# A change to a kernel

A Trainium2 kernel in raw Bass. Each change is traced through the code before it is run; then its result is given, and at the end why.

## The inputs

From the reference program:

~~~python
D_MODEL = 1024
BATCH = 1
SEQ = 256
DEPTH = 1
N_BRANCH = 4
BRANCH_W = D_MODEL // 2
DN_HEADS = 4
DN_DK = BRANCH_W // DN_HEADS
DN_DV = BRANCH_W // DN_HEADS
DN_CHUNK = 64
CONV_W = 4
GM_GROUPS = 4
GM_CH = BRANCH_W // GM_GROUPS
GM_CHUNK = 128
SW_HEADS = 8
SW_KV_HEADS = 2
SW_HD = BRANCH_W // SW_HEADS
SW_WINDOW = 128
SW_BLOCK = 128
MEM_LEN = 256
XM_HEADS = 4
XM_HD = BRANCH_W // XM_HEADS
EPS = 1e-6
NEG_INF = -1e30
IN_SPLITS = [
    3 * BRANCH_W,
    BRANCH_W,
    DN_HEADS,
    DN_HEADS,
    2 * BRANCH_W,
    BRANCH_W,
    SW_HEADS * SW_HD,
    SW_KV_HEADS * SW_HD,
    SW_KV_HEADS * SW_HD,
    BRANCH_W,
    XM_HEADS * XM_HD,
    BRANCH_W,
    N_BRANCH * D_MODEL,
]
D_IN = sum(IN_SPLITS)
DEPTH_2 = 2
N_MIXERS = 2
RMS_EPS = 1e-6
FFN_HIDDEN = 2816
Q_BLOCK = 128
NEG = -1e30
MLA_HEADS = 16
MLA_Q_LORA = 384
MLA_KV_LORA = 256
MLA_NOPE = 64
MLA_ROPE = 32
MLA_V = 64
ROPE_THETA = 10000.0
NSA_HEADS = 16
NSA_GROUPS = 4
NSA_QK = 64
NSA_V = 64
def setup_inputs(seed=0):
    out = dict(first_inputs(seed))
    for name, value in second_inputs(seed + 1).items():
        if name != "x":
            out[name + "_2"] = value
    return out
def setup_inputs(seed=0):
    import zlib
    import numpy as np
    out = dict(_drawn_inputs(seed))
    spreads = {}
    factors = {'norm_mem': 5.956,
     'sinks': 6.086,
     'ffn_norm_a_2': 8.0,
     'mix_norm_2': 8.0,
     'ffn_norm_b_2': 8.0,
     'final_norm_2': 32.648,
     'mla_q_norm_2': 8.0,
     'mla_kv_norm_2': 8.0,
     'nsa_cmp_pos_k_2': 22.44,
     'nsa_cmp_pos_v_2': 30.912,
     'rel_bias_2': 4.884}
    for name, (base, spread) in spreads.items():
        noise = np.random.default_rng([zlib.crc32(name.encode()), seed]).standard_normal(out[name].shape)
        drawn = base * np.exp(spread * noise) if base else spread * noise
        out[name] = __import__('jax').numpy.asarray(drawn.astype(out[name].dtype))
    for name, factor in factors.items():
        out[name] = (out[name] * factor).astype(out[name].dtype)
    return out
~~~

## The kernel

This version passes the check below. Parts that the changes do not touch are left out, as marked.

~~~python
import numpy as np
from contextlib import ExitStack
import concourse.bass as bass
from concourse import mybir
F32 = mybir.dt.float32
F32R = mybir.dt.float32r
ALU = mybir.AluOpType
ACT = mybir.ActivationFunctionType
AX = mybir.AxisListType
P = 128
S = 256
TT = S // P
D = 1024
KC = D // P
TW = 2048
CW = TW // KC
SLOTS = 3
# ... lines 18 to 23 left out
DN_H = 4
# ... lines 25 to 32 left out
PAIRS = TT * DN_H
# ... lines 34 to 82 left out
LEVELS = 7
# ... lines 84 to 90 left out
def constants():
# ... lines 92 to 108 left out
    level = np.zeros((P, LEVELS, P), np.float32)
# ... lines 110 to 122 left out
def lay_out(a):
# ... lines 124 to 144 left out
    for j in range(2):
        rows = slice(512 * j, 512 * j + 512)
# ... lines 147 to 175 left out
    last = np.concatenate([win_m[:, 512:640], np.zeros((D, 64), np.float32), rope, rope[:, 16:],
                           rope[:, :16]], axis=1)
# ... lines 178 to 202 left out
    con, level, hot = constants()
# ... lines 204 to 220 left out
def build(nc, A, out):
    ctx = ExitStack()
    with ctx:
# ... lines 224 to 228 left out
        high = [sb(f"high{i}", [P, TW + 32], F32R) for i in range(SLOTS)]
        low = [sb(f"low{i}", [P, TW + 32], F32R) for i in range(SLOTS)]
# ... lines 231 to 238 left out
        SCR = 14336
# ... lines 240 to 248 left out
        scr = sb("scr", [P, SCR])
# ... lines 250 to 259 left out
        ps = [ctx.enter_context(nc.psum_tensor(f"ps{i}", [P, 512], F32)) for i in range(4)]
# ... lines 261 to 273 left out
        ident, upto, ones = (c_(n, P) for n in ("ident", "upto", "ones"))
        causal, window = c_("causal", 256), c_("window", 256)
        used_small = [0]
        def tiny(w):
            used_small[0] += w
            assert used_small[0] <= 960
            return small[:, used_small[0] - w:used_small[0]]
        def r3(ap, a):
            return ap.rearrange("p (a b) -> p a b", a=a)
# ... lines 283 to 299 left out
        mls = carve(late, [("kv", 512), ("kvn", 512), ("diag", 512), ("v0", 1040)], 4352)
        mlb = carve(scr, [("sq", 1280), ("rows", 512)])
# ... lines 302 to 311 left out
        def s_(name):
            if name not in sems:
                sems[name] = ctx.enter_context(nc.semaphore(name))
            return sems[name]
        raw_here = [s_(f"raw_here{i}") for i in range(SLOTS)]
        w_high, w_low, w_used = s_("w_high"), s_("w_low"), s_("w_used")
# ... lines 318 to 328 left out
        def split_high(act, t, i=None):
# ... lines 330 to 333 left out
            nc.scalar.activation(high_of(t, slice(0, n)), raw[t % SLOTS][:, 0:n], ACT.Copy).then_inc(w_high, 1)
        def split_low(dve, t, i=None):
            dve.wait_ge(w_high, val(t + 1, by(i, SLOTS)))
            n = TW if i is not None else USED.get(PLAN[t], TW)
            nc.vector.tensor_tensor(low_of(t, slice(0, n)), raw[t % SLOTS][:, 0:n],
                                    high_of(t, slice(0, n)).bitcast(F32), ALU.subtract).then_inc(w_low, 1)
        def split_low_half(dve, t, half):
            if half == 0:
                dve.wait_ge(w_high, t + 1)
            c = slice(TW // 2 * half, TW // 2 * half + TW // 2)
            ins = nc.vector.tensor_tensor(low_of(t, c), raw[t % SLOTS][:, c], high_of(t, c).bitcast(F32),
# ... lines 345 to 351 left out
        class Chain:
            def __init__(self, eng, name):
                self.eng, self.sem, self.n = eng, s_(name), 0
# ... lines 355 to 357 left out
            def link(self, ins):
                self.mark(ins)
                self.eng.wait_ge(self.sem, self.n)
# ... lines 361 to 377 left out
        turned, turn_high, turn_low = s_("turned"), s_("turn_high"), s_("turn_low")
# ... lines 379 to 383 left out
        def pe_turn(pe, name, waits={}):
            src = TURNS[name][0]
            for b, count, chunks in turn_banks(name):
# ... lines 387 to 392 left out
                last.then_inc(turned, 1)
        def act_turn(act, name, banks=slice(None)):
            _, _, gain, high_, _ = TURNS[name]
            for b, count, chunks in turn_banks(name)[banks]:
                act.wait_ge(turned, count)
# ... lines 398 to 406 left out
        def dve_turn(dve, name, banks=slice(None)):
            _, _, gain, high_, low_ = TURNS[name]
            for b, count, chunks in turn_banks(name)[banks]:
                dve.wait_ge(turn_high, count)
                if gain is None:
                    n = len(chunks)
                    last = nc.vector.tensor_tensor(low_[:, 2 * b:2 * b + n, :], r3(turn_bank(name, b)[:, 0:256 * n], n),
                                                   high_[:, 2 * b:2 * b + n, :].bitcast(F32), ALU.subtract)
                else:
                    for c in chunks:
                        at = 256 * (c - 2 * b)
                        last = nc.vector.scalar_tensor_tensor(
                            out=low_[:, c, :], in0=ps[b][:, at:at + 256], scalar=vcol(gain, c),
                            in1=high_[:, c, :].bitcast(F32), op0=ALU.mult, op1=ALU.subtract)
# ... lines 421 to 423 left out
        x_ready = s_("x_ready")
        UPDATES = ["post", "ffn0", "mla", "ffn1", "ffn2", "nsa", "ffn3"]
        NORM_OF = {"f0": "post", "mx0": "ffn0", "f1": "mla", "f2": "ffn1", "mx1": "ffn2", "f3": "nsa",
                   "final": "ffn3"}
        PARTS = 4
        def updated(name, part=PARTS - 1):
            return PARTS * UPDATES.index(name) + part + 1
        def by_rows(name):
            return NORM_OF[name].startswith("ffn")
        NORMS = ["mem", "pre", "post", "f0", "mx0", "f1", "f2", "mx1", "f3", "final"]
        SCALED = ["pre"]
        LATE = ["f0", "mx0", "f1", "f2", "mx1", "f3"]
        SPREAD = ["mem", "f0", "f1", "f2", "mx1", "f3"]
        norm_src = {"mem": scr[:, 0:TT * D].rearrange("p (t c) -> p t c", t=TT)}
# ... lines 438 to 444 stand in the diff
        MEAN = D ** -0.5
        part_mean = {"post": tiny(TT * 2), "final": tiny(TT * 2)}
        squared, final_squared = s_("squared"), 4
        norm_sum, norm_root, norm_scaled = (s_(n) for n in ("norm_sum", "norm_root", "norm_scaled"))
# ... lines 449 to 459 left out
        def pool_norm(pool, ch, name, tiles=range(TT)):
            n = NORMS.index(name)
            for t in tiles:
                pool.wait_ge(norm_sum, TT * n + t + 1)
                ch.link(nc.gpsimd.tensor_scalar(norm_ms[name][:, t:t + 1], norm_ss[name][:, t:t + 1], 1.0 / D, EPS,
                                                ALU.mult, ALU.add))
                nc.gpsimd.tensor_tensor(norm_rs[name][:, t:t + 1], norm_ms[name][:, t:t + 1], power[:, 0:1],
                                        ALU.pow).then_inc(norm_root, 1)
        def pool_both_norms(pool, ch, name):
            n = NORMS.index(name)
            pool.wait_ge(norm_sum, TT * n + TT)
            ch.link(nc.gpsimd.tensor_scalar(norm_ms[name], norm_ss[name], 1.0 / D, EPS, ALU.mult, ALU.add))
            nc.gpsimd.tensor_tensor(norm_rs[name], norm_ms[name], power[:, 0:TT], ALU.pow).then_inc(norm_root, TT)
# ... lines 473 to 476 left out
        def pool_last_part(pool, ch, name, t, count):
            at = TT * NORMS.index(name) + t + 1
# ... lines 479 to 483 left out
            nc.gpsimd.tensor_tensor(norm_rs[name][:, t:t + 1], norm_ms[name][:, t:t + 1], power[:, 0:1], ALU.pow)\
                .then_inc(norm_root, 1)
        def root_here(eng, name, t=TT - 1):
            eng.wait_ge(norm_root, TT * NORMS.index(name) + t + 1)
        def dve_norm(dve, name):
            src = norm_src.get(name, x)
            for t in range(TT):
                root_here(dve, name, t)
                nc.vector.tensor_scalar(xs[:, t, :], src[:, t, :], norm_rs[name][:, t:t + 1], None, ALU.mult)\
                    .then_inc(norm_scaled, 1)
        def pe_norm(pe, name):
            n = SCALED.index(name)
            for t in range(TT):
                pe.wait_ge(norm_scaled, TT * n + t + 1)
                for b, _, chunks in turn_banks(name):
                    for c in chunks:
                        at = 256 * (c - 2 * b) + P * t
                        last = nc.tensor.transpose(ps[b][:, at:at + P], xs[:, t, P * c:P * c + P], ident)
# ... lines 502 to 510 stand in the diff
            return bank[:, S * (c % 2):S * (c % 2) + S]
        def late_at(name, chunk):
            return KC * LATE.index(name) + chunk + 1
        def pair_at(name, chunk):
            return PARTS * LATE.index(name) + chunk // 2 + 1
        def pe_late_turn(pe, name, t, chunks, part):
            pe.wait_ge(x_ready, updated(NORM_OF[name], part))
            for c in chunks:
                ins = nc.tensor.transpose(late_bank(name, c)[:, P * t:P * t + P], x[:, t, P * c:P * c + P], ident)
                if t == TT - 1 and c % 2:
                    ins.then_inc(late_turned, 1)
        def act_late_turn(act, name, chunks):
            for c in chunks:
                if c % 2 == 0:
                    act.wait_ge(late_turned, pair_at(name, c))
                ins = nc.scalar.activation(nth[:, c, :], late_bank(name, c), ACT.Copy, scale=vcol(LATE_GAIN[name], c))
                if c % 2:
                    ins.then_inc(late_high, 1)
        def dve_late_turn(dve, name, chunks):
            for c in chunks:
                dve.wait_ge(late_high, pair_at(name, c))
                nc.vector.scalar_tensor_tensor(out=ntl[:, c, :], in0=late_bank(name, c), scalar=vcol(LATE_GAIN[name], c),
                                               in1=nth[:, c, :].bitcast(F32), op0=ALU.mult,
                                               op1=ALU.subtract).then_inc(late_low, 1)
        def pool_late_root(pool, ch, name):
            if name in LATE:
# ... lines 537 to 560 stand in the diff
            act.wait_ge(late_spread, n + 1)
            nc.scalar.activation(root_row[:, :], root_bank(name)[:, 0:S], ACT.Copy).then_inc(late_root, 1)
        def root_row_here(eng, name):
            eng.wait_ge(late_root, SPREAD.index(name) + 1)
        root_two = root_row[:, :].unsqueeze(1).broadcast_to([P, 2, S])
# ... lines 566 to 604 left out
        def pe_plain(pe, name, kind, after=None, acts=NT_):
# ... lines 606 to 622 left out
        def half_here(eng, name):
            eng.wait_ge(half_done, HALVES.index(name) + 1)
# ... lines 625 to 650 left out
        def pe_first_feature(pe, name, norm):
# ... lines 652 to 655 left out
            def with_high(j, ks):
                for k in ks:
                    pe.wait_ge(late_high, pair_at(norm, k))
# ... lines 659 to 661 left out
            def with_low(j, ks):
                for k in ks:
                    pe.wait_ge(late_low, late_at(norm, k))
# ... lines 665 to 736 left out
        def spread(ap, n):
# ... lines 738 to 748 left out
        def pe_y(pe, name, c):
# ... lines 750 to 755 left out
            if c % 2:
                last.then_inc(turned, 1)
        def act_y(act, name, b):
            act.wait_ge(turned, y_turned(name, b))
# ... lines 760 to 929 left out
        def dve_units(dve, ch, first, n, evac, lead, sinks=False, y=None, weigh=None, splits=()):
# ... lines 931 to 961 left out
        def bc(ap, n):
            return ap.unsqueeze(2).broadcast_to([ap.shape[0], ap.shape[1], n])
# ... lines 964 to 968 left out
        def zeroed_here(eng, name):
            eng.wait_ge(zeroed, ZEROED.index(name) + 1)
        def mixer_root_here(eng, name):
            eng.wait_ge(mixer_root, MIXERS.index(name) + 1)
# ... lines 973 to 984 left out
        sw_turned = s_("sw_turned")
        sw_vt = xm["q"][:, 0:S]
        gm_loaded, gm_sum, gm_vn, gm_wmask, gm_mixed, gm_y, gm_high, gm_low = (
            s_("gm_" + n) for n in ("loaded", "sum", "vn", "wmask", "mixed", "y",
                                    "high", "low"))
        gm_ss, gm_ms, gm_rs = tiny(TT), tiny(TT), tiny(TT)
        d_ba = tiny(16)
        d_beta, d_z, d_az, d_l, d_sp, d_ea, d_g, d_egc, d_dm, d_ekd = (tiny(PAIRS) for _ in range(10))
        d_gc = tiny(16)
        d_ss, d_ms, d_rs = tiny(16), tiny(16), tiny(16)
        d_os, d_om, d_or = tiny(PAIRS), tiny(PAIRS), tiny(PAIRS)
# ... lines 996 to 1001 left out
        d_E, d_Es, d_Lm = (dn["cact"][:, 1024 * n:1024 * n + 1024] for n in range(3))
        d_L, d_A = dn["kb"], dn["qt"]
        d_Lms = [d_Lm, d_Es]
# ... lines 1005 to 1011 left out
        pair = lambda ap, n: ap[:, P * n:P * n + P]
        HALF = P // 2
        quarter = lambda ap, n: ap[:, HALF * n:HALF * n + HALF]
# ... lines 1015 to 1025 stand in the diff
        kn_ = lambda t: [tok[:, t, 4 + h, :] for h in range(DN_H)]
        qn_ = lambda t: [tok[:, t, h, :] for h in range(DN_H)]
        DN_TURNS = [
            (kn_(0), dn["kt"][:, 0:512], 0), (kn_(1), dn["kt"][:, 512:1024], 1),
            (qn_(0), dn["qt"][:, 0:512], 2), (qn_(1), dn["qt"][:, 512:1024], 3),
            ([pair(dn["kb"], h) for h in range(4)], d_kbt[:, 0:512], FREE),
            ([pair(dn["kb"], 4 + h) for h in range(4)], d_kbt[:, 512:1024], 7),
            ([pair(d_qg, h) for h in range(4)], dn["qgt"], 0),
# ... lines 1034 to 1042 left out
        def ml_evac(p, o, inv):
            return nc.vector.tensor_tensor(pair_of_heads(as3(ml["y"], TT), 2 * p - MLA0, MLA_V), o, spread(inv, MLA_V),
                                           ALU.mult)
        stack_high, stack_low = s_("stack_high"), s_("stack_low")
# ... lines 1047 to 1054 left out
        def dve_low_queries(q, j, src):
            for own, other, heads in halves_of_heads(q, j):
                last = nc.vector.tensor_tensor(heads[other], r3(src, 2)[own], heads[own].bitcast(F32), ALU.subtract)
# ... lines 1058 to 1082 left out
        def pe_ffn(pe, f, follow=None):
# ... lines 1084 to 1086 left out
            def first_gate():
# ... lines 1088 to 1094 left out
                def narrow_(j, ks):
                    for k in ks:
                        pe.wait_ge(late_high, pair_at(name, k))
                        nc.tensor.matmul(ps[4 + j][:, S:2 * S], w[1][:, k, P * j:P * j + P], nth[:, k, :],
                                         start=k == 0, stop=False, skip_group_check=True)
                def wide(j, ks):
                    for k in ks:
                        pe.wait_ge(late_low, late_at(name, k))
# ... lines 1103 to 1234 left out
        def dve_ffn(dve, f, follow=None, tail={}):
# ... lines 1236 to 1254 left out
            def rest(c, i=None):
                dve.wait_ge(ff_hhigh, val(c + 1, by(i, 1)))
                nc.vector.tensor_tensor(htl[:, :, :], r3(ff["h"], 2), hth[:, :, :].bitcast(F32), ALU.subtract)\
                    .then_inc(ff_hlow, 1)
            def update(q):
# ... lines 1260 to 1265 left out
                nc.vector.scalar_tensor_tensor(out=xo, in0=ps[2 * tt + half][:, :],
                                               scalar=half_rs[f"f{f}"][:, tt:tt + 1], in1=xo, op0=ALU.mult,
                                               op1=ALU.add).then_inc(x_ready, 1)
            split_low(dve, tb + 2)
# ... lines 1270 to 1275 stand in the diff
            hidden(n0)
            rest(n0)
            gate_sum(n0 + 1)
# ... lines 1279 to 1301 left out
            nc.vector.tensor_tensor(htl_last, r3(ff["h"], 2), hth_last.bitcast(F32), ALU.subtract).then_inc(ff_hlow, 1)
# ... lines 1303 to 1323 left out
        def pe_merged_turn(pe, half, t):
# ... lines 1325 to 1329 left out
            last.then_inc(turned, 1)
        def act_merged(act, half, t):
            act.wait_ge(turned, merged_turned(half, t))
# ... lines 1333 to 1408 left out
        def dve_merge_half(dve, n, half, turned_before=False):
# ... lines 1410 to 1417 left out
            for tt in range(TT):
# ... lines 1419 to 1421 left out
                if n > 1:
                    dve.wait_ge(mg_add, 4 * (n - 2) + 2 * half + tt + 1)
                nc.vector.tensor_tensor(mg["prod"][:, c], ps[tt][:, :], mg["sg"][:, c], ALU.mult).then_inc(mg_mul, 1)
# ... lines 1425 to 1433 stand in the diff
                eng.wait_ge(w_used, TILE[f"uq{j}"] + 1)
            else:
                eng.wait_ge(ml_q, j + 1)
        def uk_here(eng, b):
            if b == 3:
                eng.wait_ge(w_used, TILE["uk"] + 1)
            else:
# ... lines 1441 to 1447 stand in the diff
        cos_, sin_ = c_("cos", S), c_("sin", S)
        (ns_w1, ns_tbl, ns_line, ns_linec, ns_lined, ns_bias, ns_hid, ns_kc, ns_cmpd, ns_vc,
         ns_cs, ns_cm, ns_ce, ns_posed, ns_ct, ns_ctc, ns_co, ns_cy, ns_pos, ns_gt, ns_gate) = (
            s_("ns_" + n) for n in ("w1", "tbl", "line", "linec", "lined", "bias", "hid", "kc",
                                    "cmpd", "vc", "cs", "cm", "ce", "posed", "ct", "ctc", "co", "cy",
                                    "pos", "gt", "gate"))
        n_gate = tiny(TT * 48)
        n_hid = [tiny(64), tiny(64)]
        n_pos, n_kc = tiny(2), tiny(NSA_G * 2 * NCMP)
        n_mx, n_sum, n_inv, n_cg = (tiny(TT * NSA_H) for _ in range(4))
        n_ag = [tiny(2 * TT) for _ in range(2)]
        kc2 = n_kc.rearrange("p (g two n) -> p g two n", g=NSA_G, two=2)
        w2s = sb("w2s", [P, 2, 64])
        poss = r3(tiny(CMP_L), 2)
# ... lines 1462 to 1472 left out
        first_scaled, final_weighted = s_("first_scaled"), s_("final_weighted")
        final_gain = scr[:, 4096:4096 + D]
        def finished(q):
            return scr[:, 6144 + 512 * q:6656 + 512 * q]
# ... lines 1477 to 1480 left out
        def _(sp):
# ... lines 1482 to 1491 left out
            for t in range(SLOTS, 2 * SLOTS):
                sp.wait_ge(w_low, t - SLOTS + 1)
                sp.dma_start(raw[t % SLOTS][:], A["stream"][t]).then_inc(raw_here[t % SLOTS], 16)
                if t == SLOTS:
                    sp.dma_start(x[:, :, :], A["x"]).then_inc(x_here, 16)
                    sp.dma_start(con[:, CON["upto"]:NCON], A["con"][:, CON["upto"]:NCON]).then_inc(row_here, 16)
# ... lines 1498 to 1528 left out
        def _(pool):
# ... lines 1530 to 1541 left out
            pool.dma_start(xs[:, 1, 0:LEVELS * P], A["level"]).then_inc(dn_level, 16)
            pool.wait_ge(gm_sum, TT)
            ch.link(nc.gpsimd.tensor_scalar(gm_ms, gm_ss, 1.0 / BW, EPS, ALU.mult, ALU.add))
# ... lines 1545 to 1548 left out
            ch.link(nc.gpsimd.tensor_scalar(d_ms, d_ss, 1.0, EPS, ALU.mult, ALU.add))
            nc.gpsimd.tensor_tensor(d_rs, d_ms, power, ALU.pow).then_inc(mixer_root, 1)
            pool.wait_ge(dn_osum, 1)
            ch.link(nc.gpsimd.tensor_scalar(d_om, d_os, 1.0 / P, EPS, ALU.mult, ALU.add))
            nc.gpsimd.tensor_tensor(d_or, d_om, power[:, 0:PAIRS], ALU.pow).then_inc(mixer_root, 1)
# ... lines 1554 to 1564 left out
            pool.dma_start(line, nt_["line"][0:NSA_H, :]).then_inc(ns_lined, 16)
            for v in ml_v_:
                last = nc.gpsimd.memset(v[:, :, MLA_V:MLA_V + 1], 1.0)
# ... lines 1568 to 1583 stand in the diff
            pool_late_root(pool, ch, "f1")
            pool.wait_ge(x_ready, updated("mla"))
            pool.wait_ge(ns_lined, 16)
# ... lines 1587 to 1601 left out
            pool_late_root(pool, ch, "mx1")
# ... lines 1603 to 1620 left out
        def _(act):
# ... lines 1622 to 1629 left out
            act.dma_start(con[:, 0:CON["upto"]], A["con"][:, 0:CON["upto"]]).then_inc(ident_here, 16)
            act_norm(act, "mem", (0,))
            act.wait_ge(ident_here, 16)
            for b in range(4):
# ... lines 1634 to 1636 left out
                nc.scalar.activation(high_of(0, c), raw[0][:, c], ACT.Copy).then_inc(w_high if b == 3 else first_high, 1)
            for b in range(2):
# ... lines 1639 to 1643 left out
                nc.scalar.activation(high_of(1, c), raw[1][:, c], ACT.Copy).then_inc(w_high if b else first_high, 1)
# ... lines 1645 to 1694 left out
            act.wait_ge(w_high, TILE["gmu0"] + 1)
# ... lines 1696 to 1720 left out
            for j in range(6):
                name = f"dn{j}"
                act_step(act, name)
                if j == 3:
                    act.wait_ge(dn_absz, 1)
                    nc.scalar.activation(r3(d_beta, TT), r3(d_ba, TT)[:, :, 0:DN_H], ACT.Sigmoid).then_inc(dn_exps, 1)
                    nc.scalar.activation(d_ea, rowof("alog", PAIRS), ACT.Exp).then_inc(dn_exps, 1)
# ... lines 1728 to 1734 left out
                last.then_inc(dn_tap0, 1)
# ... lines 1736 to 1742 left out
            act.wait_ge(dn_tok, 6)
# ... lines 1744 to 1749 left out
            act.wait_ge(dn_gcd, 1)
            nc.scalar.activation(d_egc, d_gc[:, 0:PAIRS], ACT.Exp).then_inc(dn_egs, 1)
            nc.scalar.activation(d_ekd, d_dm, ACT.Exp).then_inc(dn_egs, 1)
            act.wait_ge(dn_diff, PAIRS)
# ... lines 1754 to 1764 left out
            for l in range(1, LEVELS):
# ... lines 1766 to 1773 left out
                if l < LEVELS - 1:
                    for b in range(2):
                        act.wait_ge(dn_back, 2 * (l - 1) + b + 1)
# ... lines 1777 to 1782 left out
                        last.then_inc(dn_side, 1)
# ... lines 1784 to 1824 left out
            for j in range(3):
# ... lines 1826 to 1836 left out
                last.then_inc(ml_chigh, 1)
            act_step(act, "uq0")
            act.wait_ge(ml_spread, 1)
            nc.scalar.activation(m_rows[64:128, 0:S], ps[7][64:128, 0:S], ACT.Copy).then_inc(ml_rows, 1)
            for j in (1, 2):
                if j == 2:
                    act.wait_ge(ml_kvm, 1)
                    nc.scalar.activation(ch_[:, 3:5, :], m_kvn, ACT.Copy).then_inc(ml_kvhigh, 1)
# ... lines 1845 to 1850 left out
                if j == 1:
                    act.wait_ge(ml_spread, 2)
                    nc.scalar.activation(m_rows[:, S:2 * S], ps[7][:, S:2 * S], ACT.Copy).then_inc(ml_rows, 1)
# ... lines 1854 to 1933 left out
        def _(dve):
            ch = Chain(dve, "dve_chain")
            for b in range(4):
                c = slice(512 * b, 512 * b + 512)
                dve_turn(dve, "mem", slice(b, b + 1))
                if b == 3:
                    dve.wait_ge(w_high, 1)
# ... lines 1941 to 1944 left out
            for b in range(2):
                c = slice(1024 * b, 1024 * b + 1024)
                if b:
                    dve.wait_ge(w_high, 2)
# ... lines 1949 to 1991 left out
            def dve_whole_split(part):
                if part == 0:
# ... lines 1994 to 1996 left out
                    dve.wait_ge(w_high, t)
                    nc.vector.tensor_copy(high_of(t), raw[t % SLOTS][:, :]).then_inc(w_high, 1)
# ... lines 1999 to 2018 left out
            ch.link(nc.vector.tensor_tensor(gm["u"], gm["u"], gm["z"], ALU.mult))
# ... lines 2020 to 2029 left out
            nc.vector.tensor_tensor(ytl[:, 1], r3(gm["sq"], 4), yth[:, 1].bitcast(F32), ALU.subtract)\
# ... lines 2031 to 2033 left out
            for j in range(6):
                name = f"dn{j}"
                dve_step(dve, name)
                dve.wait_ge(dn_tap0, j + 1)
                if j == 1:
                    dve.wait_ge(dn_bas, 1)
                    ch.link(nc.vector.tensor_copy(d_ba, ps[3][:, 0:16]))
                    ch.link(nc.vector.tensor_tensor(r3(d_z, TT), r3(d_ba, TT)[:, :, DN_H:2 * DN_H],
                                                    r3(rowof("dtb", PAIRS), TT), ALU.add))
                    nc.vector.scalar_tensor_tensor(out=d_az, in0=d_z, scalar=-1.0, in1=d_z, op0=ALU.mult,
                                                   op1=ALU.max).then_inc(dn_absz, 1)
                if j == 3:
# ... lines 2046 to 2053 stand in the diff
                        ins = nc.vector.scalar_tensor_tensor(out=cact[:, c, :], in0=cin[:, c, tap:tap + S],
                                                             scalar=w, in1=cact[:, c, :], op0=ALU.mult,
                                                             op1=ALU.add)
# ... lines 2057 to 2060 left out
                    if tap < 3:
                        ch.join()
            for j in range(6):
# ... lines 2064 to 2078 stand in the diff
                    .then_inc(dn_diff, 1)
            dve_step(dve, FIRST[0][1])
            mixer_root_here(dve, "dn_in")
            rs = r3(d_rs, TT)
            ch.link(nc.vector.tensor_scalar(rs[:, :, 0:DN_H], rs[:, :, 0:DN_H], float(P) ** -0.5, None, ALU.mult))
            for t in range(TT):
                ch.mark(nc.vector.tensor_tensor(tok[:, t, 0:8, :], tok[:, t, 0:8, :], bc(d_rs[:, 8 * t:8 * t + 8], P),
# ... lines 2086 to 2088 left out
            for t in range(TT):
                ch.mark(nc.vector.tensor_tensor(kb[:, t], tok[:, t, 4:8, :], bc(d_beta[:, 4 * t:4 * t + 4], P),
# ... lines 2091 to 2093 left out
            nc.vector.tensor_tensor(r3(dn["rw"], 4), kb[:, 1], bc(d_egc[:, 4:8], P), ALU.mult)
            nc.vector.tensor_tensor(r3(dn["kd"], 4), tok[:, 0, 4:8, :], bc(d_ekd[:, 0:4], P), ALU.mult)
            nc.vector.tensor_tensor(r3(d_qg, 4), tok[:, 1, 0:4, :], bc(d_egc[:, 4:8], P), ALU.mult)\
# ... lines 2097 to 2109 left out
            dve.wait_ge(dn_level, 16)
# ... lines 2111 to 2129 left out
            for b in range(2):
                dve.wait_ge(dn_p, b + 1)
                nc.vector.tensor_tensor(r3(d_T[:, 512 * b:512 * b + 512], 4), rep(ident, 4), r3(ps[b][:, :], 4),
                                        ALU.subtract).then_inc(dn_t, 1)
            for l in range(1, LEVELS):
# ... lines 2135 to 2150 left out
                if l == 2:
                    dve.wait_ge(dn_la, 2)
                    nc.vector.tensor_tensor(r3(d_A, PAIRS), r3(d_A, PAIRS), rep(upto, PAIRS), ALU.mult).then_inc(dn_la, 1)
# ... lines 2154 to 2163 left out
            nc.vector.tensor_tensor(d_vn, d_u[:, 512:1024], ps[7][:, :], ALU.subtract).then_inc(dn_vnd, 1)
# ... lines 2165 to 2170 left out
            nc.vector.tensor_reduce(d_os, r3(d_P, PAIRS), AX.X, ALU.add).then_inc(dn_osum, 1)
# ... lines 2172 to 2212 left out
            for j in range(2):
                name = f"mlain{j}"
                dve_step(dve, name)
                dve.wait_ge(ml_chigh, j + 1)
# ... lines 2217 to 2223 left out
            dve.wait_ge(ml_chigh, 3)
# ... lines 2225 to 2233 left out
            ch.link(nc.vector.tensor_scalar(m_e, norm_ms["mx0"], EPS, None, ALU.mult))
            dve.wait_ge(ml_sum, 1)
            for n, width in enumerate((MLA_QL, MLA_KVL)):
                c = slice(TT * n, TT * n + TT)
                nc.vector.scalar_tensor_tensor(out=m_ms[:, c], in0=ps[6][:, c], scalar=1.0 / width, in1=m_e,
                                               op0=ALU.mult, op1=ALU.add).then_inc(ml_ms, 1)
            ch.join()
            dve.wait_ge(ml_rows, 1)
            nc.vector.tensor_tensor(kr[64:128, S:2 * S], kr[64:128, 0:S], m_rows[64:128, 0:S],
                                    ALU.mult).then_inc(ml_kr, 1)
# ... lines 2244 to 2249 left out
            for j in (1, 2):
                if j == 2:
                    dve.wait_ge(ml_rows, 2)
                    nc.vector.tensor_tensor(m_kvn, m_kv, rep(m_rows[:, S:2 * S], 2), ALU.mult).then_inc(ml_kvm, 1)
                    dve.wait_ge(ml_rs, 1)
                    ch.link(nc.vector.tensor_scalar(q_negscale, m_rs[:, 0:TT], -MLA_SCALE, None, ALU.mult))
                    dve.wait_ge(ml_kvhigh, 1)
                    nc.vector.tensor_tensor(cl_[:, 3:5, :], m_kvn, ch_[:, 3:5, :].bitcast(F32), ALU.subtract)\
                        .then_inc(ml_kvlow, 1)
# ... lines 2259 to 2296 left out
                dve_step(dve, names[3])
            add_to_x("f1", [f"mlao{j}" for j in range(4)])
            dve_ffn(dve, 1, "f2")
# ... lines 2300 to 2306 stand in the diff
                dst = xx5[m][:, 0:NSA_G, :].rearrange("p (c two) s -> p two c s", two=2)
                for g in range(2):
                    c = slice(64 * g, 64 * g + 64)
                    nc.vector.tensor_tensor(dst[0:64, g], src[c], root_two[c], ALU.mult)
                    ins = nc.vector.tensor_tensor(dst[64:128, g, :, 0:S - 1], src[c, :, 1:S], root_two[c, :, 1:S],
# ... lines 2312 to 2356 left out
            for t in range(TT):
# ... lines 2358 to 2364 left out
                nc.vector.tensor_tensor(st, st, bc(n_mx[:, c], k), ALU.subtract).then_inc(ns_cm, 1)
# ... lines 2366 to 2418 left out
        def _(pe):
# ... lines 2420 to 2425 left out
            for t in range(TT):
                pe.wait_ge(mem_here[t], 16)
                for b, _, chunks in turn_banks("mem"):
# ... lines 2429 to 2431 left out
                    if t == TT - 1:
                        last.then_inc(turned, 1)
# ... lines 2434 to 2508 left out
            for g in range(4):
                last = nc.tensor.transpose(pair(ps[0], g), pair(gm["w"], g), ident)
# ... lines 2511 to 2514 left out
            for g in range(4):
                for t in range(TT):
                    at = 256 * (g % 2) + P * t
                    last = nc.tensor.matmul(ps[1 + g // 2][:, at:at + P], gm["v"][:, 512 * t + P * g:512 * t + P * g + P],
                                            pair(gm["wt"], g), start=True, stop=True)
            last.then_inc(gm_mixed, 1)
            pe_plain(pe, "ba", "N")
            for j in range(6):
                pe_plain(pe, f"dn{j}", "F")
                if j == 0:
                    wait_bank(pe, "ba")
                    for t in range(TT):
                        last = nc.tensor.transpose(ps[3][:, 8 * t:8 * t + 8], d_bat[:, P * t:P * t + P],
                                                   ident[0:2 * DN_H, 0:2 * DN_H])
                    last.then_inc(dn_bas, 1)
# ... lines 2530 to 2532 left out
            for j in range(6):
                pe.wait_ge(dn_act, j + 1)
                if j >= 4:
                    pe.wait_ge(dn_tok, j - 3)
                for t in range(TT):
                    for c in range(2):
# ... lines 2539 to 2553 stand in the diff
            pe_first_gate(pe, 1, 0)
            pe.wait_ge(dn_ready, 1)
            for n, (src, _, b) in enumerate(DN_TURNS):
                if n == 1:
                    pe.wait_ge(dn_diff, PAIRS)
# ... lines 2559 to 2562 left out
                for h in range(DN_H):
                    last = nc.tensor.transpose(pair(ps[b], h), src[h], ident)
                last.then_inc(dn_fm, 1)
            for rhs, first_pair, bank, from_act, from_dve in ((dn["qt"], 0, 3, 2, 2), (d_kbt, 0, 1, 3, 2),
# ... lines 2567 to 2569 left out
                for n in range(first_pair, first_pair + 4):
                    last = nc.tensor.matmul(pair(ps[bank], n % 4), pair(dn["kt"], n), pair(rhs, n),
# ... lines 2572 to 2580 left out
            for b in range(2):
                pe.wait_ge(dn_lm, b + 1)
                for n in range(4 * b, 4 * b + 4):
                    last = nc.tensor.transpose(pair(ps[b], n % 4), pair(d_Lms[0], n), ident)
# ... lines 2585 to 2589 left out
            for l in range(1, LEVELS - 1):
                for b in range(2):
# ... lines 2592 to 2594 left out
                    else:
                        pe.wait_ge(dn_side, 2 * (l - 2) + b + 1)
# ... lines 2597 to 2606 left out
                for b in range(2):
# ... lines 2608 to 2614 left out
                    last.then_inc(dn_back, 1)
                    if b == 0:
                        z_pieces(Z_AT[l - 1], Z_AT[l])
            for b in range(2):
                pe.wait_ge(dn_side, 2 * (LEVELS - 3) + b + 1)
# ... lines 2620 to 2699 left out
            pe_idle_products(ident, causal[:, 0:P], 2, ps[3][:, P:2 * P])
            pe_late_turn(pe, "f0", 1, range(4), 2)
            pe_idle_products(ident, causal[:, 0:P], 2, ps[3][:, P:2 * P])
            pe_ffn(pe, 0, "mx0")
            pe_first_feature(pe, "mlain0", "mx0")
            pe_plain(pe, "mlain1", "F")
            pe_plain(pe, "mlain2", "F")
            wait_bank(pe, "mlain0")
            wait_bank(pe, "mlain1")
            C_ = (ch_, cl_)
# ... lines 2710 to 2715 stand in the diff
                    for c in range(2):
                        last = by_feature(ps[2 * (j % 2) + b][:, S * c:S * c + S], slot(t, 3, 512), P * (2 * b + c),
                                          C_, 3)
                    last.then_inc(w_used if b else ml_q, 1)
                    if j == 0 and b == 0:
                        pe.wait_ge(ml_chigh, 3)
                        for n, chunks in enumerate((range(3), range(3, 5))):
                            for tt in range(TT):
                                at = TT * n + tt
                                for c in chunks:
                                    last = nc.tensor.matmul(ps[6][:, at:at + 1], m_sq[:, c, P * tt:P * tt + P],
# ... lines 2727 to 2737 stand in the diff
            pe.wait_ge(ml_rows, 2)
            pe.wait_ge(ml_kvlow, 1)
            t = TILE["uk"]
# ... lines 2741 to 2867 left out
~~~

## The check

Each version is built for the chip and then run in the instruction-level simulator with its race detector on. The run must end, and the outputs must be finite and agree with the reference within bounds. A version can fail by a data race, a semaphore race, a deadlock, NaN or inf, wrong values, a read of memory that it has not written, or a refusal by the build. The simulator fills memory that was never written with NaN and refuses most reads of bytes that still belong to an earlier tile.

## Change 1, to the kernel above

~~~diff
--- before.py
+++ after.py
@@ -438,7 +438,8 @@
         norm_ss = {n: tiny(TT) for n in NORMS}
         norm_ms = {n: tiny(TT) for n in NORMS}
         norm_rs = {n: tiny(TT) for n in NORMS}
-        half_rs = {n: tiny(TT) for n in LATE}
+        half_rs = {f"f{f}": tiny(TT) for f in range(4)}
+        half_root = s_("half_root")
         power = tiny(16)
         one_col = tiny(1)
         mark_col = tiny(1)
@@ -502,9 +503,8 @@
                     if t == TT - 1:
                         last.then_inc(turned, 1)
         LATE_GAIN = {"f0": "fa0", "mx0": "mx0", "f1": "fb0", "f2": "fa1", "mx1": "mx1", "f3": "fb1"}
-        late_turned, late_high, late_low, late_diag, late_spread, late_root = (
-            s_("late_" + n) for n in ("turned", "high", "low", "diag", "spread", "root"))
-        diag = scr[:, SCR - 512:SCR - 256].rearrange("p (t c) -> p t c", t=TT)
+        late_turned, late_high, late_low, late_spread, late_root = (
+            s_("late_" + n) for n in ("turned", "high", "low", "spread", "root"))
         root_row = scr[:, SCR - 256:SCR]
         def late_bank(name, c):
             bank = ps[((6, 7, 0, 2) if by_rows(name) else (0, 1, 2, 3))[c // 2]]
@@ -537,24 +537,19 @@
                 pool_both_norms(pool, ch, name)
             else:
                 pool_norm(pool, ch, name)
-            n = SPREAD.index(name)
-            root_here(pool, name)
-            if n:
-                pool.wait_ge(late_spread, n)
             if name in half_rs:
-                nc.gpsimd.tensor_scalar(half_rs[name], norm_rs[name], 0.5, 1.0, ALU.mult, ALU.mult)
-            for t in range(TT):
-                nc.gpsimd.tensor_scalar(diag[:, t, :], ident, norm_rs[name][:, t:t + 1], 1.0, ALU.mult, ALU.mult)\
-                    .then_inc(late_diag, 1)
+                root_here(pool, name)
+                nc.gpsimd.tensor_scalar(half_rs[name], norm_rs[name], 0.5, 1.0, ALU.mult, ALU.mult).then_inc(half_root, 1)
+        def across(column):
+            return column.broadcast_to([P, P])
         def root_bank(name):
             return ps[6 if name == "mem" else 0]
         def pe_late_root(pe, name):
-            n = SPREAD.index(name)
-            pe.wait_ge(late_diag, TT * (n + 1))
+            root_here(pe, name)
             if name in LATE:
                 pe.wait_ge(late_low, late_at(name, KC - 1))
             for t in range(TT):
-                last = nc.tensor.matmul(root_bank(name)[:, P * t:P * t + P], ones, diag[:, t, :], start=True, stop=True)
+                last = nc.tensor.transpose(root_bank(name)[:, P * t:P * t + P], across(norm_rs[name][:, t:t + 1]), ident)
             last.then_inc(late_spread, 1)
         def act_late_root(act, name):
             n = SPREAD.index(name)
@@ -1015,11 +1010,11 @@
         (dn_conv, dn_act, dn_turn, dn_tok, dn_sum, dn_ready, dn_fm, dn_fa, dn_fd, dn_absz,
          dn_exps, dn_g, dn_gcs, dn_gcd, dn_egs, dn_diff, dn_ed, dn_kk, dn_la, dn_lm, dn_p, dn_pc, dn_y,
          dn_t, dn_u, dn_uc, dn_wc, dn_o0, dn_sc, dn_vnd, dn_osum, dn_out,
-         dn_level, dn_tap0, dn_bas, dn_back, dn_side) = (
+         dn_level, dn_tap0, dn_bas, dn_back, dn_side, dn_gcr) = (
             s_("dn_" + n) for n in ("conv", "act", "turn", "tok", "sum", "ready", "fm", "fa", "fd",
                                     "absz", "exps", "g", "gcs", "gcd", "egs", "diff", "ed", "kk", "la",
                                     "lm", "p", "pc", "y", "t", "u", "uc", "wc", "o0", "sc", "vnd",
-                                    "osum", "out", "level", "tap0", "bas", "back", "side"))
+                                    "osum", "out", "level", "tap0", "bas", "back", "side", "gcr"))
         KEPT, FREE = bank_of("dn4"), bank_of("dn5")
         FIRST_GATE_BANKS = (KEPT, 6)
         FIRST_UP_BANKS = ((7, FREE), (6, 7))
@@ -1270,6 +1265,7 @@
             gate_sum(n0)
             split_low(dve, tb + 3)
             root_row_here(dve, f"f{f}")
+            dve.wait_ge(half_root, f + 1)
             gate_norm(n0)
             up_sum(n0)
             split_low(dve, tb + 4)
@@ -1425,9 +1421,9 @@
                 dve.wait_ge(mg_mul, q + 1)
                 old = mg["m"][:, c] if n > 1 else first[half][:, 512 * tt:512 * tt + 512]
                 nc.vector.tensor_tensor(mg["m"][:, c], old, mg["prod"][:, c], ALU.add).then_inc(mg_add, 1)
-        (ml_chigh, ml_sum, ml_ms, ml_rs, ml_diag, ml_spread, ml_rows, ml_kvm, ml_kvhigh, ml_kvlow, ml_kr,
+        (ml_chigh, ml_sum, ml_ms, ml_rs, ml_spread, ml_rows, ml_kvm, ml_kvhigh, ml_kvlow, ml_kr,
          ml_krd, ml_qrd, ml_q, ml_qa, ml_qd, ml_ka, ml_kd, ml_va, ml_vd, ml_v) = (
-            s_("ml_" + n) for n in ("chigh", "sum", "ms", "rs", "diag", "spread", "rows", "kvm", "kvhigh",
+            s_("ml_" + n) for n in ("chigh", "sum", "ms", "rs", "spread", "rows", "kvm", "kvhigh",
                                     "kvlow", "kr", "krd", "qrd", "q", "qa", "qd", "ka", "kd", "va", "vd", "v"))
         def uq_here(eng, j, b):
             if b:
@@ -1441,7 +1437,7 @@
                 eng.wait_ge(ml_q, 3 + b + 1)
         m_e, m_ms, m_rs = tiny(TT), tiny(4), tiny(4)
         m_sq, m_kv, m_kvn = r3(mlb["sq"], 5), r3(mls["kv"], 2), r3(mls["kvn"], 2)
-        m_diag, m_rows = r3(mls["diag"], 4), mlb["rows"]
+        m_rows = mlb["rows"]
         MLA_SCALE = (MLA_N + MLA_R) ** -0.5
         mq, mk_ = r3(ml["q"], MLA_H), r3(ml["k"], MLA_H)
         mrot = r3(mlc["rot"], 2)
@@ -1568,16 +1564,8 @@
             last.then_inc(zeroed, 1)
             pool_both_norms(pool, ch, "mx0")
             root_here(pool, "mx0")
-            for t in range(TT):
-                nc.gpsimd.tensor_scalar(m_diag[:, t, :], ident, norm_rs["mx0"][:, t:t + 1], 1.0, ALU.mult, ALU.mult)\
-                    .then_inc(ml_diag, 1)
             pool.wait_ge(ml_ms, 2)
             nc.gpsimd.tensor_tensor(m_rs, m_ms, power[:, 0:4], ALU.pow).then_inc(ml_rs, 1)
-            pool.wait_ge(ml_rs, 1)
-            for t in range(TT):
-                nc.gpsimd.tensor_scalar(m_diag[:, TT + t, :], ident, m_rs[:, TT + t:TT + t + 1], 1.0, ALU.mult, ALU.mult)\
-                    .then_inc(ml_diag, 1)
-            pool.wait_ge(ml_diag, 4)
             pool.wait_ge(ml_kr, 1)
             nc.gpsimd.tensor_copy(mk_[64:128, :, :], rep(mlc["kr"][64:128, S:2 * S], MLA_H)).then_inc(ml_krd, 1)
             pool.wait_ge(ml_krd, 1)
@@ -2046,8 +2034,8 @@
                     dve.wait_ge(dn_exps, 3)
                     ch.link(nc.vector.scalar_tensor_tensor(out=d_sp, in0=d_z, scalar=0.0, in1=d_l, op0=ALU.max,
                                                            op1=ALU.add))
-                    ch.link(nc.vector.scalar_tensor_tensor(out=d_g, in0=d_sp, scalar=-1.0, in1=d_ea, op0=ALU.mult,
-                                                           op1=ALU.mult))
+                    nc.vector.scalar_tensor_tensor(out=d_g, in0=d_sp, scalar=-1.0, in1=d_ea, op0=ALU.mult,
+                                                           op1=ALU.mult).then_inc(dn_g, 1)
                 for tap in range(1, 4):
                     for c in (2 * j, 2 * j + 1):
                         w = vcol("conv", 12 * tap + c)
@@ -2064,15 +2052,15 @@
                 dve.wait_ge(dn_turn, j + 1)
                 nc.vector.tensor_copy(tok[:, :, 2 * j:2 * j + 2, :],
                                       ps[j % 4].rearrange("p (t c d) -> p t c d", t=TT, c=2)).then_inc(dn_tok, 1)
-            nc.vector.tensor_copy(r3(d_Lm, PAIRS), bc(d_g, P)).then_inc(dn_g, 1)
+            dve.wait_ge(dn_gcs, 1)
+            ch.link(nc.vector.tensor_copy(d_gc, ps[2][:, 0:16]))
+            nc.vector.tensor_tensor(d_dm, d_gc[:, 8:16], d_gc[:, 0:8], ALU.subtract).then_inc(dn_gcd, 1)
             dve.wait_ge(dn_tok, 6)
             sqb = dn["cin"][:, 0:2048].rearrange("p (t c d) -> p t c d", t=TT, c=2 * DN_H)
             ch.link(nc.vector.tensor_tensor(sqb[:, 0], tok[:, 0, 0:8, :], tok[:, 0, 0:8, :], ALU.mult))
             nc.vector.tensor_reduce(d_ss[:, 0:8], sqb[:, 0], AX.X, ALU.add).then_inc(dn_sum, 1)
             dve_step(dve, FIRST[0][0])
-            dve.wait_ge(dn_gcs, 1)
-            ch.link(nc.vector.tensor_copy(d_gc, ps[0][:, 0:16]))
-            nc.vector.tensor_tensor(d_dm, d_gc[:, 8:16], d_gc[:, 0:8], ALU.subtract).then_inc(dn_gcd, 1)
+            dve.wait_ge(dn_gcr, 1)
             for n in range(PAIRS):
                 nc.vector.scalar_tensor_tensor(out=pair(d_E, n), in0=pair(ps[1 + n // 4], n % 4),
                                                scalar=d_gc[:, n:n + 1], in1=upto, op0=ALU.subtract, op1=ALU.mult)\
@@ -2300,7 +2288,7 @@
             dve_ffn(dve, 2, "mx1")
             for m, name in enumerate(("nkc", "nvc")):
                 if name == "nkc":
-                    dve.wait_ge(late_diag, TT * (SPREAD.index("mx1") + 1))
+                    root_here(dve, "mx1")
                 dve_step(dve, name)
                 src = r3(read_bank(dve, name), 2)
                 root_row_here(dve, "mx1")
@@ -2539,15 +2527,17 @@
                         at = 256 * t + P * c
                         last = nc.tensor.transpose(ps[j % 4][:, at:at + P], cact[:, 2 * j + c, P * t:P * t + P], ident)
                 last.then_inc(dn_turn, 1)
+            pe.wait_ge(dn_g, 1)
+            pe.wait_ge(dn_tok, 3)
+            nc.tensor.matmul(ps[2][:, 0:8], upto, d_g, start=True, stop=True)
+            nc.tensor.matmul(ps[2][:, 8:16], ones, d_g, start=True, stop=True).then_inc(dn_gcs, 1)
             wait_bank(pe, "dn5")
             pe_first_gate(pe, 0, 1)
-            pe.wait_ge(dn_g, 1)
+            pe.wait_ge(dn_gcd, 1)
             pe.wait_ge(dn_tok, 6)
-            nc.tensor.matmul(ps[0][:, 0:8], upto, d_g, start=True, stop=True)
-            nc.tensor.matmul(ps[0][:, 8:16], ones, d_g, start=True, stop=True)
             for n in range(PAIRS):
-                last = nc.tensor.matmul(pair(ps[1 + n // 4], n % 4), pair(d_Lm, n), upto, start=True, stop=True)
-            last.then_inc(dn_gcs, 1)
+                last = nc.tensor.transpose(pair(ps[1 + n // 4], n % 4), across(d_gc[:, n:n + 1]), ident)
+            last.then_inc(dn_gcr, 1)
             for b in range(2):
                 pe_first_up(pe, 0, b)
             pe.wait_ge(mg_sig, 2)
@@ -2710,6 +2700,8 @@
             for j in range(3):
                 t = TILE[f"uq{j}"]
                 weights_here(pe, t)
+                if j == 2:
+                    pe.wait_ge(w_high, t + 1)
                 for b in range(2):
                     if j == 2:
                         pe.wait_ge(ml_qd, b + 1)
@@ -2727,11 +2719,14 @@
                                                             ones[:, 0:1], start=c == chunks[0], stop=c == chunks[-1])
                         last.then_inc(ml_sum, 1)
                     if j == b and j < 2:
-                        pe.wait_ge(ml_diag, TT * j + TT)
                         if j:
+                            pe.wait_ge(ml_rs, 1)
                             pe.wait_ge(ml_rows, 1)
-                        for n in range(TT * j, TT * j + TT):
-                            last = nc.tensor.matmul(pair(ps[7], n), ones, m_diag[:, n, :], start=True, stop=True)
+                        else:
+                            root_here(pe, "mx0")
+                        for t in range(TT):
+                            root = (m_rs[:, TT:2 * TT] if j else norm_rs["mx0"])[:, t:t + 1]
+                            last = nc.tensor.transpose(pair(ps[7], TT * j + t), across(root), ident)
                         last.then_inc(ml_spread, 1)
             wait_bank(pe, "mlain2")
             pe.wait_ge(ml_ms, 2)
~~~

### Trace

1. Hunks in order.
   - Tinies: `half_rs` shrinks from six names to f0..f3; semaphore `half_root` is new.
   - `late_diag` and the `diag` view of `scr` go; `root_row` stays.
   - `pool_late_root` loses the diagonal products. `across` is new. `pe_late_root` transposes a broadcast column into bank 6 or 0.
   - `dn_gcr` is added to a tuple and its name list.
   - `dve_ffn` waits on `half_root`.
   - `ml_diag` and `m_diag` go, with the pool code that fed them.
   - DVE: `d_g` increments `dn_g` itself, the `d_Lm` copy goes, and `d_gc` is read from ps[2] earlier.
   - DVE at `nkc`: the `late_diag` wait becomes `root_here(dve, "mx1")`.
   - PE: the sums move to ps[2], the rows come from transposes of `d_gc`, `uq2` gets a `w_high` wait, and the ml spread uses transposes.

2. Operand of the transposes: `across(column)` is [128,1] broadcast to [128,128], a zero step along the free dimension, with partitions still from dim 0. The Trainium skill's TensorE page gives a transpose as `in.T @ identity`, so out[m,j] = in[j,m] = column[j] for every m. The old `ones.T @ diag` gave sum over k of diag[k,j] = column[j]. The values agree. Input, identity and PSUM bank are all F32, so the data type is kept, and 128 fp32 columns fit in a bank.

3. Who writes the column before PE reads it? `norm_rs[name]` is written by `nc.gpsimd.tensor_tensor(... ALU.pow)` carrying `.then_inc(norm_root, ...)`. `root_here(pe, name)` waits for TT*n+2: 2 for "mem" (n=0), 10 for "mx0" (n=4), 16 for "mx1" (n=7). The increment rides the writing instruction, and the pool goes through the names in order. Closed.

4. Bank of `pe_late_root`: for a LATE name, bank 0 held chunks 0,1 (or 4,5 under `by_rows`). `pe.wait_ge(late_low, late_at(name, KC - 1))` remains, and `late_low` rides the DVE read of `late_bank`, which follows ACT's read through `late_high`. The bank is quiet. For "mem", bank 6 had only the `late_diag` wait. That chain gave no more about bank 6 than the pool having finished the root, and the new wait gives the same.

5. What went with the removed pool waits? `pool.wait_ge(late_spread, n)` protected `diag` from being overwritten while PE read it, and `diag` no longer exists. `root_row` is written by ACT after `late_spread`, which is unchanged.

6. `half_rs`: the pool does `root_here(pool, name)`, then one product with `.then_inc(half_root, 1)`. Values run 1..4 for f0..f3, and DVE waits for f+1 before `gate_norm(n0)`, ahead of `update`, which reads it. Could "mx0" or "mx1" still be needed? The printed reader is `half_rs[f"f{f}"]` only. `pool_late_root` calls for some f names are in left-out lines, but the old `half_rs` needed the same calls. Tinies fall by 4 columns.

7. `dn_g`: at j=3, `d_sp` is linked, then `d_g` is written and increments `dn_g`. The removed link guarded a DVE read of `d_g` by the `d_Lm` copy, which is gone. The instruction carries one increment and the chain counter is not advanced for it, so later `ch.join()` counts stay consistent.

8. PE sums: the turning loop uses banks 0,1,2,3,0,1 for j=0..5. Bank 2 was filled at j=2 and DVE copies it with `dn_tok` 3. PE waits `dn_g` 1 and `dn_tok` 3, then writes ps[2][:, 0:8] and ps[2][:, 8:16], both start and stop. The second start clears bits, not data, as the Trainium skill's PSUM page states, so columns 0:8 survive. `dn_gcs` rides the second, and matmuls complete in program order.

9. DVE then waits `dn_gcs` 1, copies ps[2][:, 0:16], links, and computes `d_dm` with `dn_gcd`. Could this deadlock? PE reaches `dn_gcs` after j=5, needing `dn_tok` 2 for that turn, `dn_tok` 3 and `dn_g`. DVE has issued all of those before its wait. No cycle.

10. Rows: PE waits `dn_gcd` 1 (bank 2 read, `d_gc` written) and `dn_tok` 6 (bank 1 read after j=5). n=0..3 go to ps[1], n=4..7 to ps[2]. `dn_gcr` rides n=7. DVE runs `dve_step(dve, FIRST[0][0])` and then waits `dn_gcr`. Previously it waited after the same step for a signal after `pe_first_gate(pe, 0, 1)`, so PE's gate still has what it had. The new `dn_gcd` wait is satisfied by DVE work before that step. No cycle.

11. Value: the old row was sum over k of g[k]*upto[k,j]; `d_gc[j,n]` is sum over k of upto[k,j]*g[k]. Equal, with n the same column. `d_E` subtracts `d_gc[:, n:n+1]` as before.

12. Did `d_Lm` lose a needed writer? `d_Lm` is `cact[2048:3072]`. The printed read is `pair(d_Lms[0], n)` after `dn_lm`, a later fill whose line is left out; the removed content was g, which that step could not use. `d_E` overwrites cact[0:1024] after all `dn_turn`, so PE has read it. Bank 0 is next written by DN_TURNS[0] after `dn_tok` 6; banks 1 and 2 come after `dn_diff`.

13. ACT's `dn_gcd` wait is met earlier. It then reads `d_gc` and `d_dm`, both complete at that increment, and its `d_E` work still waits `dn_diff`.

14. ml spread, j=0 b=0: `root_here(pe, "mx0")`, pairs 0,1 of ps[7], `ml_spread` 1. j=1 b=1: `ml_rs` 1 (the `m_rs` pow) and `ml_rows` 1 (ACT's read of ps[7] columns 0:256), then pairs 2,3. The pow needs `ml_ms` 2, from DVE after `ml_sum`, which PE issued at j=0 b=0. No cycle, and no ACT read of ps[7] overlaps the second write. The pool goes on to `ml_kr` with nothing else depending on the diagonals.

15. `pe.wait_ge(w_high, t + 1)` at j=2: DVE's low part of tile t itself waits for `w_high` t+1 in `split_low`, so the extra wait asks for nothing beyond the low half. It adds order only. `weights_here` is left out, but the high part of `uq2` cannot depend on PE's j=2 products, which need it.

16. `nkc`: DVE's wait on `late_diag` becomes `norm_root` for mx1. `root_row_here(dve, "mx1")` still precedes the reads of `root_two`. Which bytes the old wait guarded in `dve_step` is left out; the pool's diagonal reads and writes are gone, so nothing printed is left open.

17. Weighing: no fault was found. The riskiest new access is the write of ps[2] for the rows over the sums DVE reads, closed by `pe.wait_ge(dn_gcd, 1)`. What remains uncertain is the zero-step transpose operand and the left-out users of the removed waits. The forecast is that the version passes.

Verdict before the run: it passes the check (chance of passing: 84 in 100).

### Result

The version failed with a data race.

~~~text
RaceCondition: Single-core race (core 0)
READ(high1) without proper synchronization with prior op WRITE(high1) which is Activation instruction #369, but this READ is only synchronized with Activation instructions through #368.
Prior Instruction I-1047 : ACT Activation wait:S[w_used]>=92 out=[dt.float32r@high1_set+32:[[2080, 128], [1, 1536]]] in=[dt.float32@raw1_set:[[2048, 128], [1, 1536]], 0, 1, 0] func=ActivationFunctionType.Copy  update:S[w_high]++1
Current Instruction I-6831 :  PE Matmult out=[dt.float32@ps1_set:[[512, 128], [1, 256]]] in=[dt.float32r@yth_set+1024:[[4096, 128], [1, 256]], dt.float32r@high1_set+288:[[2080, 128], [1, 128]]] start_tensor_calc=True stop_tensor_calc=False tile_size=(128, 128) tile_position=(0, 0) 
~~~

## Trying a fix

The message: PE reads `high1+288` into `ps1` unordered with ACT #369, whose `wait:S[w_used]>=92` belongs to that write; PE is ordered only through #368. In `uq0`, `j=0`, `b=1`, `c=0` give bank 2*0+1 = 1 and weight column P*(2+0) = 256, which is 288 after the 32-column offset. The change's `for t in range(TT)` stands inside the loop holding `t = TILE[f"uq{j}"]`. After the `b=0` spread, `t` is 1, so `slot(t, 3, 512)` likely names slot 1, while `weights_here` covered the real tile. That explains why `b=0` passed. At `j=1` the rebinding follows the last `slot` call. A repair must preserve `t`; renaming the inner index does so, while another wait would leave wrong weights. No other printed hunk repeats the slip.

~~~diff
--- before.py
+++ after.py
@@ -2725,7 +2725,7 @@
                         else:
                             root_here(pe, "mx0")
-                        for t in range(TT):
-                            root = (m_rs[:, TT:2 * TT] if j else norm_rs["mx0"])[:, t:t + 1]
-                            last = nc.tensor.transpose(pair(ps[7], TT * j + t), across(root), ident)
+                        for tt in range(TT):
+                            root = (m_rs[:, TT:2 * TT] if j else norm_rs["mx0"])[:, tt:tt + 1]
+                            last = nc.tensor.transpose(pair(ps[7], TT * j + tt), across(root), ident)
                         last.then_inc(ml_spread, 1)
             wait_bank(pe, "mlain2")
~~~

With `tt`, `t` keeps the tile number through both values of `b`, so `uq0` reads the slot that `weights_here` guarded, with its own weights. The earlier `tt` loop has ended, so nothing clashes, and no count or space changes. Broadcast transposes before this point raised no error. The second spread and the `mx1` wait come later and could hide another fault; their printed waits look sufficient, so passing is likely. Chance of passing: 86 in 100.

The patched version failed with a data race.

~~~text
RaceCondition: Serialization hazard (Pool instruction with Q7 core 4 reading SBUF partitions 64-79 then Pool instruction with Q7 core 0 reading SBUF partitions 64-79): the earlier instruction is Pool instruction #47 and engine Pool is only synchronized with Pool instructions through #46 when the current instruction issues; two Q7 cores both reading, or both writing, the same 16 SBUF partitions at the same time can corrupt data and hang the Pool engine (seen on trn2 hardware). Make the Pool engine wait for the earlier instruction's completion before it issues the current one.
Earlier instruction:
I-239 :  PL TensorTensor wait:S[ml_ms]>=2 out=[dt.float32@small_set+360:[[960, 128], [1, 4]]] in=[dt.float32@small_set+356:[[960, 128], [1, 4]], dt.float32@small_set+68:[[960, 128], [1, 4]]] op=AluOpType.pow  update:S[ml_rs]++1
Current instruction:
[cut]
~~~

### A second try, on top of the first

The first fault is gone; this one was hidden behind it. Pool #47 is the `m_rs` pow on all 128 partitions, with `wait:S[ml_ms]>=2`; Pool is synchronized only through #46. The current instruction is cut, but the next printed one copies `mlc["kr"][64:128, S:2 * S]` into `mk_[64:128, :, :]`. Cores count from its start partition, so core 0 reads 64-79, where core 4 read for the pow. The change removed `pool.wait_ge(ml_rs, 1)` and `pool.wait_ge(ml_diag, 4)`; `ml_kr` follows DVE's `ml_rows` wait and does not order the pow. A repair must wait for `ml_rs` before the copy. In `pool_late_root` the change likewise left the `mx1` and `mem` roots unwaited and put `half_rs` outside the signal PE takes; waits there close any likely unprinted follower.

~~~diff
--- before.py
+++ after.py
@@ -538,7 +538,8 @@
             else:
                 pool_norm(pool, ch, name)
+            root_here(pool, name)
             if name in half_rs:
-                root_here(pool, name)
                 nc.gpsimd.tensor_scalar(half_rs[name], norm_rs[name], 0.5, 1.0, ALU.mult, ALU.mult).then_inc(half_root, 1)
+                pool.wait_ge(half_root, int(name[1:]) + 1)
         def across(column):
             return column.broadcast_to([P, P])
@@ -1567,4 +1568,5 @@
             pool.wait_ge(ml_ms, 2)
             nc.gpsimd.tensor_tensor(m_rs, m_ms, power[:, 0:4], ALU.pow).then_inc(ml_rs, 1)
+            pool.wait_ge(ml_rs, 1)
             pool.wait_ge(ml_kr, 1)
             nc.gpsimd.tensor_copy(mk_[64:128, :, :], rep(mlc["kr"][64:128, S:2 * S], MLA_H)).then_inc(ml_krd, 1)
~~~

The restored wait makes the pow complete before the copy starting at partition 64. The waits in `pool_late_root` follow Pool's own increments, so they cannot deadlock; `half_root` counts 1 to 4 if the left-out calls keep the order f0 to f3. No space changes. The remaining risk is a later left-out reader that relied on a removed signal, mainly around `mx1`, which the run has not yet reached. Chance of passing: 83 in 100.

The patched version passed the check.

The run confirms that the rename and the restored `ml_rs` wait suffice together with the added waits; it was not run on a chip. The waits in `pool_late_root`, a guess at left-out followers, add more order than the message asked for and were never tested alone. "A repair must wait for `ml_rs`" is too strong: `ml_spread` 2 follows PE's `ml_rs` wait and would also order the copy.

## Why change 1 failed

The first rule is Python's scoping: a `for` rebinds its name for all code of the function that runs afterwards, later trips of enclosing loops included, until the name is assigned again. The removed loop counted with `n`, so the tile number survived. A chip would be harmed too: that half of the `uq0` products would take another slot's weights, whatever the timing (not run). The definition of `slot` is left out; the first patch changed only this name and the race on `high1` went, so slot 1 was not the tile's own.

The second rule is in the Trainium skill's GPSIMD page: consecutive Pool instructions are no barrier between Q7 cores. Pool's own waits for its pow and its diagonals kept them apart.

The trace in hindsight. Step 14 went wrong twice. It checked banks, semaphores and cycles of the spread and assumed that the block left nothing behind; the trip after it, `j = 0`, `b = 1`, was not run through `slot(t, 3, 512)`. It also let Pool go on to `ml_kr` because nothing else depended on the diagonals, without asking what the removed self-waits ordered between Pool instructions on different start partitions. Step 5, which asked what went with the removed Pool waits, named only the one on `late_spread` and missed `root_here(pool, name)` for `mem` and `mx1`; no run showed a fault there.

Step 15's finding that the `w_high` wait only adds order stands; that wait, at `j = 2`, comes too late for this read.

Step 17 therefore named the wrong place as riskiest: the `ps[2]` rows and the zero-step transposes also stand in the patched version.

To carry over. When a change rewrites a loop inside a larger Python loop, compare its loop variable with every name still used after it, in later trips too, and run the trip that follows it by hand. When it removes a wait from an engine, above all one on the engine's own semaphore, check which instructions of that engine the wait kept apart.
